# A change to a kernel

A Trainium2 kernel in raw Bass for eight cores. Each change is traced through the code before it is run; then its result is given, and at the end why.

## The inputs

From the reference program:

~~~python
D_MODEL = 2048
BATCH = 4
SEQ = 2048
DEPTH = 1
DA_HEADS = 8
DA_HEAD_DIM = 64
D_ATTN = DA_HEADS * 2 * DA_HEAD_DIM
ROPE_THETA = 500000.0
ROT_DIM = DA_HEAD_DIM // 4
Q_BLOCK = 128
D_CONV = 1024
CONV_WIDTH = 31
NORM_EPS = 1e-6
SUBLN_EPS = 1e-5
LN_EPS = 1e-5
SPLITS = (D_ATTN, D_ATTN, D_ATTN, D_ATTN, 2 * D_CONV, D_CONV, D_MODEL, D_MODEL)
D_IN = D_ATTN * 4 + 2 * D_CONV + D_CONV + 2 * D_MODEL
kernel_name = 'hybrid_diffattn_conformer_gated_merge'
def setup_inputs(seed: int = 0) -> dict:
    key = jax.random.key(seed)
    ks = jax.random.split(key, 20)
    f32 = jnp.float32
    L = DEPTH
    def nrm(k, shape, scale):
        return jax.random.normal(k, shape, f32) * scale
    return {
        'x': jax.random.normal(ks[0], (BATCH, SEQ, D_MODEL), f32),
        'norm_pre_w': 1.0 + nrm(ks[1], (L, D_MODEL), 0.01),
        'w_in': nrm(ks[2], (L, D_MODEL, D_IN), D_MODEL ** -0.5),
        'lambda_q1': nrm(ks[3], (L, DA_HEAD_DIM), 0.1),
        'lambda_k1': nrm(ks[4], (L, DA_HEAD_DIM), 0.1),
        'lambda_q2': nrm(ks[5], (L, DA_HEAD_DIM), 0.1),
        'lambda_k2': nrm(ks[6], (L, DA_HEAD_DIM), 0.1),
        'subln_w': 1.0 + nrm(ks[7], (L, 2 * DA_HEAD_DIM), 0.01),
        'w_o_attn': nrm(ks[8], (L, D_ATTN, D_MODEL), D_ATTN ** -0.5),
        'b_glu': nrm(ks[9], (L, 2 * D_CONV), 0.01),
        'w_dw': nrm(ks[10], (L, CONV_WIDTH, D_CONV), CONV_WIDTH ** -0.5),
        'b_dw': nrm(ks[11], (L, D_CONV), 0.01),
        'ln_g': 1.0 + nrm(ks[12], (L, D_CONV), 0.01),
        'ln_b': nrm(ks[13], (L, D_CONV), 0.01),
        'w_pw2': nrm(ks[14], (L, D_CONV, D_MODEL), D_CONV ** -0.5),
        'b_pw2': nrm(ks[15], (L, D_MODEL), 0.01),
        'w_out': nrm(ks[16], (L, D_MODEL, D_MODEL), D_MODEL ** -0.5),
        'norm_post_w': 1.0 + nrm(ks[17], (L, D_MODEL), 0.01),
    }
~~~

## The kernel

This version passes the check below. Parts that the changes do not touch are left out, as marked.

~~~python
import math
from contextlib import ExitStack
import numpy as np
import ml_dtypes
import concourse.bass as bass
import concourse.mybir as mybir
from concourse.bass_utils import run_bass_kernel_spmd
F32 = mybir.dt.float32
BF16 = mybir.dt.bfloat16
I32 = mybir.dt.int32
AF = mybir.ActivationFunctionType
ALU = mybir.AluOpType
AX = mybir.AxisListType
D = 2048
S = 2048
NB = 4
DIN = 11264
C_Q, C_K, C_V, C_ZA, C_GLU, C_ZC, C_GA, C_GC = 0, 1024, 2048, 3072, 4096, 6144, 7168, 9216
LAM_INIT = 0.8 - 0.6 * math.exp(-0.3 * 0)
ROPE_THETA = 500000.0
CF_BGLU, CF_BDW, CF_LNG, CF_LNB, CF_BPW2, CF_WPRE, CF_SUBLN, CF_N = 0, 16, 24, 32, 40, 56, 72, 200
CW_N = 512
CB_ID, CB_TRI, CB_P32, CB_N = 0, 128, 256, 288
class Trk:
    ENG = ('pe', 'act', 'dve', 'pool', 'sp')
    def __init__(self, nc, es, sem, dsem):
        self.nc = nc
        self.es = es
        self.sem = sem
        self.cnt = {k: 0 for k in self.ENG}
        self.seen = {k: {} for k in self.ENG}
        self.prog = {k: [] for k in self.ENG}
        self.lastw = {}
        self.readers = {}
        self.dsem = dsem
        self.dcnt = {}
        self.pe_dirty = False
    def _wait(self, e, key, val):
        if self.seen[e].get(key, 0) >= val:
            return
        if key == e and val > self.cnt[e]:
            return
        self.seen[e][key] = val
        self.prog[e].append(('wait', key, val))
    def _deps(self, e, reads, writes):
        best = {}
# ... lines 47 to 58 left out
    def _record(self, tok, reads, writes):
        for r in reads:
            lst = self.readers.setdefault(r, [])
            for i, (k, v) in enumerate(lst):
                if k == tok[0]:
                    lst[i] = (k, max(v, tok[1]))
                    break
            else:
                lst.append(tok)
        for w in writes:
            self.lastw[w] = tok
            self.readers[w] = []
    def op(self, e, fn, reads=(), writes=(), sig=True):
        self._deps(e, reads, writes)
        if sig:
            self.cnt[e] += 1
            tok = (e, self.cnt[e])
            if e == 'pe':
                self.pe_dirty = False
        else:
            tok = (e, self.cnt[e] + 1)
            if e == 'pe':
                self.pe_dirty = True
        self.prog[e].append(('op', fn, sig))
        self._record(tok, reads, writes)
        return tok
    def dma(self, e, out, in_, reads=(), writes=(), key=None):
        assert key is not None
        if key not in self.dsem:
            self.dsem[key] = self.es.enter_context(self.nc.semaphore("d%d" % len(self.dsem)))
        self._deps(e, reads, writes)
        self.dcnt[key] = self.dcnt.get(key, 0) + 16
        self.prog[e].append(('dma', (out, in_), key))
        tok = (key, self.dcnt[key])
        self._record(tok, reads, writes)
        return tok
    def handover(self, olds, news):
        best = {}
        for o in olds:
            tk = self.lastw.get(o)
            toks = list(self.readers.get(o, ()))
            if tk is not None:
                toks.append(tk)
            for k, v in toks:
                best[k] = max(best.get(k, 0), v)
        for n in news:
            merged = dict(best)
            for k, v in self.readers.get(n, ()):
                merged[k] = max(merged.get(k, 0), v)
            self.readers[n] = list(merged.items())
    def wait_all_dma(self, e, keys):
        for k in keys:
            self._wait(e, k, self.dcnt[k])
# ... lines 112 to 135 left out
    def run(self, e, eng):
        sem = self.sem[e]
        for it in self.prog[e]:
            if it[0] == 'wait':
                k = it[1]
                eng.wait_ge(self.sem[k] if k in self.sem else self.dsem[k], it[2])
            elif it[0] == 'op':
                ins = it[1](eng)
                if it[2]:
                    ins.then_inc(sem, 1)
            else:
                eng.dma_start(out=it[1][0], in_=it[1][1]).then_inc(self.dsem[it[2]], 16)
def emit(nc, half_d, progs):
    for t in progs:
        t.check()
    def run(e, eng):
        half = eng.value_load(half_d[0:1, 0:1])
        with eng.If(half < 1):
            progs[0].run(e, eng)
        with eng.Else():
            progs[1].run(e, eng)
    with nc.Block() as block:
        @block.tensor
        def _(eng):
            run('pe', eng)
        @block.scalar
        def _(eng):
            run('act', eng)
        @block.vector
        def _(eng):
            run('dve', eng)
        @block.gpsimd
        def _(eng):
            run('pool', eng)
        @block.sync
        def _(eng):
            run('sp', eng)
def panel_cols():
    def rng(c, n=256):
        return list(range(c, c + n))
    def dims(c, j):
        return [c + 64 * hc + 8 * jj + d for jj in (2 * j, 2 * j + 1) for hc in range(16) for d in range(8)]
    p = [rng(C_GLU + 128 * c, 128) + rng(C_GLU + 1024 + 128 * c, 128) for c in range(8)]
    p += [rng(C_ZA + 256 * g) for g in range(4)]
    p += [dims(C_Q, j) for j in range(4)] + [dims(C_K, j) for j in range(4)]
    p += [rng(C_V), rng(C_V + 256), rng(C_ZC), rng(C_V + 512), rng(C_V + 768), rng(C_ZC + 256), rng(C_ZC + 512), rng(C_ZC + 768)]
    for k in range(8):
        p += [rng(C_GA + 256 * k), rng(C_GC + 256 * k)]
    return p
P_GLU, P_ZA, P_Q0, P_Q, P_K0, P_K, P_F = 0, 8, 12, 13, 16, 17, 28
P_V = (20, 21, 23, 24)
P_ZC = (22, 25, 26, 27)
LAST = {0: 2, 1: 2, 2: 3}
ND = 144
# ... lines 190 to 229 left out
def build():
    nc = bass.Bass("TRN2", target_bir_lowering=False)
    def dram(name, shape, dt, kind="ExternalInput"):
        return nc.dram_tensor(name, shape, dt, kind=kind).ap()
    half_d = dram("half", [1, 1], I32)
    io = {"xf": dram("xf", [S * D], F32),
          "xr": dram("xr", [1152, D], F32),
          "wp": dram("wp", [44, 128, 4096], F32),
          "wop": dram("wop", [8, 128, 4096], F32),
# ... lines 239 to 249 left out
    with es:
        ps = es.enter_context(nc.psum_tensor("ps", [128, 4096], F32))[:, :]
        sem = {k: es.enter_context(nc.semaphore("s_" + k)) for k in Trk.ENG}
        dsem = {}
        progs = []
        for half in range(2):
            with ExitStack() as mem:
                t = Trk(nc, es, sem, dsem)
                program(nc, t, Half(half), io, ps, mem)
                progs.append(t)
        emit(nc, half_d, progs)
    return nc
class Bump:
    def __init__(self, base, at=0):
        self.base, self.at = base, at
    def bf(self, n):
        v = self.base[:, self.at // 2:self.at // 2 + n]
        self.at += 2 * n
        return v
    def f32(self, n):
        v = self.base[:, self.at // 2:self.at // 2 + 2 * n].bitcast(F32)
        self.at += 4 * n
        return v
    def skip(self, n):
        self.at += n
        return self
def program(nc, t, H, io, ps, mem):
    NO, NH, NU, NX, HALO, NT, NK = H.no, H.nh, H.nu, H.nx, H.halo, H.nt, H.nk
    XM, FM = max(n for _, n in H.xg), max(n for _, n in H.fg)
    NG = len(H.fg)
    KG = H.kg
    half = H.half
    def sb(name, cols, dt):
        return mem.enter_context(nc.sbuf_tensor("%s%d" % (name, half), [128, cols], dt))[:, :]
    hTo_a = sb("hTo", 16 * NH, BF16)
    hTx_a = sb("hTx", 16 * NX, BF16) if NX else None
    wring = sb("wring", 16384, BF16)
    zoz_a = sb("zoz", NT * 1024, BF16)
    uT_a = sb("uT", 8 * NU, BF16)
    R1 = sb("R1", NH, F32)
    cfs = sb("cfs", CF_N + 2 + 17, F32)
    cbs = sb("cbs", CB_N, BF16)
    small = sb("small", 600, F32)
    r1 = sb("r1", 48640 if half == 0 else 38336, BF16)
    hTo = hTo_a.rearrange("p (a n) -> p a n", a=16)
    hTx = hTx_a.rearrange("p (a n) -> p a n", a=16) if NX else None
    uT = uT_a.rearrange("p (c n) -> p c n", c=8)
    zoz = zoz_a.rearrange("p (i n) -> p i n", i=NT)
    ident = cbs[:, CB_ID:CB_ID + 128]
    tri = cbs[:, CB_TRI:CB_TRI + 128]
    p32 = cbs[:, CB_P32:CB_P32 + 32]
    bglu = cfs[:, CF_BGLU:CF_BGLU + 16]
    bdw = cfs[:, CF_BDW:CF_BDW + 8]
    lng = cfs[:, CF_LNG:CF_LNG + 8]
    lnb = cfs[:, CF_LNB:CF_LNB + 8]
    bpw2 = cfs[:, CF_BPW2:CF_BPW2 + 16]
    wpre = cfs[:, CF_WPRE:CF_WPRE + 16]
    sublnw = cfs[:, CF_SUBLN:CF_SUBLN + 128]
    eps6 = cfs[:, CF_N:CF_N + 1]
    eps5 = cfs[:, CF_N + 1:CF_N + 2]
    neglam = cfs[:, CF_N + 2:CF_N + 3]
    bpw2x = cfs[:, CF_N + 3:CF_N + 19]
    rgrp = small[:, 0:9].rearrange("p (g i) -> p g i", g=3)
    rcol = small[:, 16:32]
    nt_v, nt_i, nt_a, nt_b = (small[:, 64 + 16 * k:80 + 16 * k] for k in range(4))
    lamt = small[:, 128:136]
    ssq2 = small[:, 136:145]
    sq2 = small[:, 145:154]
    rstd2 = small[:, 154:163]
    rsv = small[:, 164:324].rearrange("p (k b c) -> p k b c", k=40, b=2)
    ssqh = small[:, 324:396].rearrange("p (h i) -> p h i", h=8)
    rstdh = small[:, 396:468].rearrange("p (h i) -> p h i", h=8)
    onesf = small[:, 468:596]
    def bank(b, n=512, off=0):
        return ps[:, 512 * b + off:512 * b + off + n]
    def bank_bf(b):
        return ps[:, 512 * b:512 * b + 512].bitcast(BF16)
    m = Bump(r1)
    So = m.f32(NH)
    Sx = m.f32(NX) if NX else None
    So_end = m.at
    u4 = m.bf(4 * NU).rearrange("p (j n) -> p j n", j=4)
    wdg = [m.bf(1024).rearrange("p (k n) -> p k n", k=32) for k in range(2)]
    ysq = m.f32(FM)
    md = Bump(r1)
    dgx = [md.f32(128) for k in range(9)] if NX else []
    mq = Bump(r1, So_end)
    xsq = [mq.f32(4 * XM) for k in range(2)]
    m.at = max(m.at, mq.at)
    z_at = m.at
    ta = [m.f32(XM) for k in range(2)]
    tg_b = [m.f32(XM) for k in range(2)]
    mz = Bump(r1, z_at)
    zat = [mz.f32(512) for k in range(2)]
    assert mz.at <= m.at
    dg = [m.f32(128) for k in range(3)]
    rx_at = m.at
    xso = [m.f32(4 * 160).rearrange("p (a n) -> p a n", a=4) for k in range(4)] if NX else []
    Rx = Bump(r1, rx_at).f32(NX) if NX else None
    xs_at = m.at
    s1 = m.f32(NO)
    s2 = m.f32(NO)
    yT = m.f32(8 * NO).rearrange("p (c n) -> p c n", c=8)
    mx = Bump(r1, xs_at)
    xs = [mx.f32(4 * XM) for k in range(7)]
    assert mx.at <= m.at
    cw = m.f32(CW_N)
    w4v = cw[:, 0:256].rearrange("p (c k) -> p c k", c=8)
    lamv = cw[:, 256:512]
    m = Bump(r1, So_end)
    csb = m.f32(2 * FM)
    crs = m.f32(2 * FM)
    rp = [m.f32(2 * FM) for k in range(2)]
    kst = [m.bf(FM) for k in range(4)]
    m = Bump(r1)
    KT = [m.bf(128 * NK) for k in range(2)]
    QT = [m.bf(NO) for k in range(2)]
    VA = [m.bf(NK * 260).rearrange("p (m h e) -> p m h e", m=NK, h=2) for k in range(2)]
    ET = [m.bf(1024).rearrange("p (c n) -> p c n", c=2) for k in range(3)]
    osb = [m.f32(128 * NT).rearrange("p (i n) -> p i n", i=NT) for k in range(2)]
    accs = [m.f32(520)[:, 0:516].rearrange("p (b c n) -> p b c n", b=2, c=2) for k in range(4)]
    t0s = m.f32(256).rearrange("p (b n) -> p b n", b=2)
# ... lines 372 to 389 left out
    me = Bump(hTo_a)
    xr = [me.f32(D) for k in range(2)]
    ost = [me.f32(D), me.f32(D) if half == 0 else m.f32(D)]
    mu = Bump(uT_a)
    junkG = mu.bf(D)
    wvs = mu.f32(D)
    def load_panel(k, slot):
        dst = wring[:, 4096 * slot:4096 * (slot + 1)]
        for c in range(4):
            t.dma('pool', dst[:, 1024 * c:1024 * (c + 1)], io["wp"][k, :, 1024 * c:1024 * (c + 1)],
                  writes=[('W', slot, c)], key=('Wk', slot, c))
    loaded = set()
    def load_upto(k):
        for n in range(k + 1):
            if n < P_F and n not in loaded:
                loaded.add(n)
                load_panel(n, n % 4)
    def panel(k):
        load_upto(LAST.get(k, k + 3))
        slot = k % 4
        return (wring[:, 4096 * slot:4096 * (slot + 1)].rearrange("p (a n) -> p a n", a=16),
                [('W', slot, c) for c in range(4)])
    t.dma('act', cfs[:, 0:CF_N], io["cf"], writes=['cf'], key='cf')
    t.dma('act', cbs, io["cb"], writes=['cb'], key='cb')
    t.op('dve', lambda e: e.memset(small[:, 0:468], 0.0), writes=['small'])
    t.op('dve', lambda e: e.memset(onesf, 1.0 / 1024), writes=['onesf'])
    t.op('dve', lambda e: e.memset(eps6, 1e-6), writes=['eps6'])
    t.op('dve', lambda e: e.memset(eps5, 1e-5), writes=['eps5'])
    def lam_setup():
        for k in range(2):
            lv = lamv[:, 128 * k:128 * k + 64]
            t.op('dve', lambda e, k=k, lv=lv: e.tensor_tensor(out=lv, in0=lv, in1=lamv[:, 128 * k + 64:128 * k + 128], op=ALU.mult),
                 reads=['cw'], writes=[('lj', k)])
            t.op('dve', lambda e, k=k, lv=lv: e.tensor_reduce(out=lamt[:, k:k + 1], in_=lv, axis=AX.X, op=ALU.add),
                 reads=[('lj', k), 'small'], writes=[('lam', k)])
        t.op('act', lambda e: e.activation(out=lamt[:, 2:4], in_=lamt[:, 0:2], func=AF.Exp), reads=[('lam', 0), ('lam', 1)], writes=['lam2'])
        t.op('dve', lambda e: e.scalar_tensor_tensor(out=neglam, in0=lamt[:, 3:4], scalar=-LAM_INIT, in1=lamt[:, 2:3],
                                                     op0=ALU.add, op1=ALU.subtract), reads=['lam2'], writes=['neglam'])
    def rsqrt_ops(out, src, n, scale, eps, rd, wr):
        v, ti, a, b = nt_v[:, 0:n], nt_i[:, 0:n], nt_a[:, 0:n], nt_b[:, 0:n]
        f = [lambda: t.op('dve', lambda e: e.tensor_scalar(out=v, in0=src, scalar1=scale, scalar2=eps, op0=ALU.mult, op1=ALU.add),
                          reads=rd + ['small'], writes=['nt_v']),
             lambda: t.op('dve', lambda e: e.tensor_scalar(out=ti.bitcast(I32), in0=v.bitcast(I32), scalar1=1, scalar2=None,
                                                           op0=ALU.logical_shift_right), reads=['nt_v', 'small'], writes=['nt_i']),
             lambda: t.op('dve', lambda e: e.tensor_scalar(out=b, in0=v, scalar1=-0.5, scalar2=None, op0=ALU.mult),
                          reads=['nt_v', 'small'], writes=['nt_b']),
             lambda: t.op('dve', lambda e: e.tensor_scalar(out=out.bitcast(I32), in0=ti.bitcast(I32), scalar1=-1.0, scalar2=float(0x5f3759df),
                                                           op0=ALU.mult, op1=ALU.add), reads=['nt_i', 'small'], writes=wr)]
        step = [lambda: t.op('dve', lambda e: e.tensor_tensor(out=a, in0=out, in1=out, op=ALU.mult), reads=wr + ['small'], writes=['nt_a']),
                lambda: t.op('dve', lambda e: e.tensor_tensor(out=a, in0=a, in1=b, op=ALU.mult), reads=['nt_a', 'nt_b'], writes=['nt_a']),
                lambda: t.op('dve', lambda e: e.scalar_tensor_tensor(out=out, in0=a, scalar=1.5, in1=out, op0=ALU.add, op1=ALU.mult),
                             reads=['nt_a'] + wr, writes=wr)]
        return f + 3 * step
    def rsqrt(*a):
        for f in rsqrt_ops(*a):
            f()
    def piece(base, c, n, q, k):
        at = (base + c) * D + 512 * n * q
        return io["xf"][at:at + 512 * n].rearrange("(p a n) -> p a n", p=128, a=4)
    def x_load(idx):
        g, q = divmod(idx, 4)
        c, n = H.xg[g]
        t.dma('sp', xs[idx % 8][:, :, 0:n], piece(0, c, n, q, idx), writes=[('xs', idx % 8)], key=('xs', idx % 8))
    def xt_load(idx):
        g, q = divmod(idx, 4)
        c, n = H.xtg[g]
        t.dma('sp', xso[idx % 4], piece(NH, c, n, q, idx), writes=[('xso', idx % 4)], key=('xso', idx % 4))
    def x_half(xv, nm, q, n, dst, hn):
        if q % 2 == 0:
            t.op('dve', lambda e: e.tensor_tensor(out=dst, in0=xv, in1=wpre[:, 4 * q:4 * q + 4].unsqueeze(2).to_broadcast([128, 4, n]), op=ALU.mult),
                 reads=[nm, 'cf'], writes=[hn])
        else:
            for a in range(4):
                t.op('act', lambda e, a=a: e.activation(out=dst[:, a, :], in_=xv[:, a, :], func=AF.Copy, scale=wpre[:, 4 * q + a:4 * q + a + 1]),
                     reads=[nm, 'cf'], writes=[hn])
    def x_sum(xv, nm, q, sv, sn):
        t.op('dve', lambda e: e.tensor_tensor(out=xv[:, 0:2, :], in0=xv[:, 0:2, :], in1=xv[:, 2:4, :], op=ALU.add), reads=[nm], writes=[nm])
        if q == 0:
            t.op('dve', lambda e: e.tensor_tensor(out=sv, in0=xv[:, 0, :], in1=xv[:, 1, :], op=ALU.add), reads=[nm], writes=[sn])
        else:
            t.op('dve', lambda e: e.tensor_tensor(out=sv, in0=sv, in1=xv[:, 0, :], op=ALU.add), reads=[nm, sn], writes=[sn])
            t.op('dve', lambda e: e.tensor_tensor(out=sv, in0=sv, in1=xv[:, 1, :], op=ALU.add), reads=[nm, sn], writes=[sn])
    def own_half(idx):
        g, q = divmod(idx, 4)
        c, n = H.xg[g]
        x_half(xs[idx % 8][:, :, 0:n], ('xs', idx % 8), q, n, hTo[:, 4 * q:4 * q + 4, c:c + n], ('hTo', g, q))
    def own_sq(idx):
        n = H.xg[idx // 4][1]
        t.op('act', lambda e: e.activation(out=xsq[idx % 2][:, :, 0:n], in_=xs[idx % 8][:, :, 0:n], func=AF.Square),
             reads=[('xs', idx % 8)], writes=[('xsq', idx % 2)])
    def own_sum(idx):
        g, q = divmod(idx, 4)
        c, n = H.xg[g]
        x_sum(xsq[idx % 2][:, :, 0:n], ('xsq', idx % 2), q, So[:, c:c + n], ('So', g))
    def oth_half(idx):
        k, q = divmod(idx, 4)
        c, n = H.xtg[k]
        xv, nm = xso[idx % 4], ('xso', idx % 4)
        x_half(xv, nm, q, n, hTx[:, 4 * q:4 * q + 4, c:c + n], ('hTx', k, q))
        t.op('act', lambda e: e.activation(out=xv, in_=xv, func=AF.Square), reads=[nm], writes=[nm])
    def oth_sum(idx):
        k, q = divmod(idx, 4)
        c, n = H.xtg[k]
        x_sum(xso[idx % 4], ('xso', idx % 4), q, Sx[:, c:c + n], ('Sx', k))
    def halo_copy():
        t.op('dve', lambda e: e.tensor_copy(out=hTx[:, :, NX - 32:NX], in_=hTo[:, :, 0:32]), reads=[('hTo', 0, q) for q in range(4)],
             writes=[('hTx', 7, q) for q in range(4)])
        t.op('dve', lambda e: e.tensor_copy(out=Sx[:, NX - 32:NX], in_=So[:, 0:32]), reads=[('So', 0)], writes=[('Sx', 7)])
    own_res = [('hTo', g, q) for g in range(3) for q in range(4)]
    oth_res = [('hTx', k, q) for k in range(8) for q in range(4)] if NX else []
    own_r = [('R1', g) for g in range(3)]
    def sum_cols(srcs, rd):
        for i, sv in enumerate(srcs):
            t.op('pe', lambda e, i=i, sv=sv: e.matmul(bank(6, 1, i), lhsT=sv, rhs=onesf[:, 0:1], start=True, stop=True),
                 reads=['onesf'] + rd, writes=[('ps', 6)], sig=(i == len(srcs) - 1))
    def tiles_of(g):
        c, n = H.xg[g]
        return [c, c + 128, c + n - 128]
    def own_sums(g):
        sum_cols([So[:, c:c + 128] for c in tiles_of(g)], [('So', g)])
        rsqrt(rgrp[:, g, :], bank(6, 3), 3, 1024.0 / D, 1e-6, [('ps', 6)], [('rgrp', g)])
        for i in range(3):
            t.op('dve', lambda e, i=i: e.tensor_scalar(out=dg[i], in0=ident, scalar1=rgrp[:, g, i:i + 1], scalar2=1024.0, op0=ALU.mult, op1=ALU.mult),
                 reads=['cb', ('rgrp', g)], writes=[('dg', i)])
    def own_factors(g):
        c0, n = H.xg[g]
        for i, c in enumerate(tiles_of(g)):
            t.op('pe', lambda e, i=i, c=c: e.matmul(bank(7, 128, c - c0), lhsT=onesf, rhs=dg[i], start=True, stop=True),
                 reads=['onesf', ('dg', i)], writes=[('ps', 7)])
        t.op('act', lambda e: e.activation(out=R1[:, c0:c0 + n], in_=bank(7, n), func=AF.Copy), reads=[('ps', 7)], writes=[('R1', g)])
    def own_cols():
        sum_cols([So[:, HALO + 128 * i:HALO + 128 * i + 128] for i in range(NT)], [('So', g) for g in range(3)])
        rsqrt(rcol[:, NX // 128:NK], bank(6, NT), NT, 1024.0 / D, 1e-6, [('ps', 6)], ['rcolo'])
    def oth_sums():
        sum_cols([Sx[:, 128 * i:128 * i + 128] for i in range(9)], [('Sx', k) for k in range(8)])
        rsqrt(rcol[:, 0:9], bank(6, 9), 9, 1024.0 / D, 1e-6, [('ps', 6)], ['rcolx'])
    def oth_factors():
        for i in range(9):
            t.op('dve', lambda e, i=i: e.tensor_scalar(out=dgx[i], in0=ident, scalar1=rcol[:, i:i + 1], scalar2=1024.0, op0=ALU.mult, op1=ALU.mult),
                 reads=['cb', 'rcolx'], writes=[('dgx', i)])
    def oth_spread():
        for g in range(3):
            b = 7 - g
            for i in range(3):
                t.op('pe', lambda e, i=i, g=g, b=b: e.matmul(bank(b, 128, 128 * i), lhsT=onesf, rhs=dgx[3 * g + i], start=True, stop=True),
                     reads=['onesf', ('dgx', 3 * g + i)], writes=[('ps', b)], sig=(i == 2))
            t.op('act', lambda e, g=g, b=b: e.activation(out=Rx[:, 384 * g:384 * g + 384], in_=bank(b, 384), func=AF.Copy),
                 reads=[('ps', b)], writes=[('Rx', g)])
    gpar = {}
    def glu_mm(cc, g):
        w, rw = panel(P_GLU + cc)
        c, n = H.xg[g]
        par = len(gpar) % 2
        gpar[cc, g] = par
        for x in (1, 0):
            for dc in range(16):
                t.op('pe', lambda e, dc=dc, x=x: e.matmul(
                    bank(2 * par + x, n), lhsT=w[:, dc, 128 * x:128 * x + 128], rhs=hTo[:, dc, c:c + n],
                    start=(dc == 0), stop=(dc == 15)), reads=[rw[dc // 4], ('hTo', g, dc // 4)], writes=[('ps', 2 * par + x)], sig=(dc == 15))
    def glu_ev(cc, g):
        par = gpar[cc, g]
# ... lines 551 to 565 left out
    def shift_load(cc):
        v = io["usc"][cc].rearrange("(j c) n -> c j n", j=4)
        for i in range(4):
            tok = t.dma('sp', u4[32 * i:32 * i + 32, :, 0:NU - 3], v[:, :, i:i + NU - 3], reads=[('usc', cc)], writes=[('u4', i)], key='u4')
        for i in range(4):
            t.lastw[('u4', i)] = tok
    def wd_build(cc):
        t.op('dve', lambda e: e.tensor_tensor(
            out=wdg[cc % 2], in0=p32.unsqueeze(1).to_broadcast([128, 32, 32]),
            in1=w4v[:, cc, :].unsqueeze(2).to_broadcast([128, 32, 32]), op=ALU.mult),
            reads=['cb', 'cw'], writes=[('wdg', cc % 2)])
    ccnt = [0]
    def conv(cc):
        rd = [('wdg', cc % 2)] + [('u4', i) for i in range(4)]
# ... lines 580 to 611 left out
        def banks(b):
            return ps[:, 512 * b:512 * (b + NG)].rearrange("p (g n) -> p g n", g=NG)[:, :, 0:FM]
        def grp(v):
            return v.rearrange("p (g n) -> p g n", g=NG)
# ... lines 616 to 620 left out
    def stats_end():
        t.op('dve', lambda e: e.reciprocal(out=s2, in_=s2), reads=all_s2, writes=all_s2)
    def ln_epi(cc):
        yn = [('yT', cc, g) for g in range(NG)]
        t.op('dve', lambda e: e.tensor_tensor(out=yT[:, cc, :], in0=yT[:, cc, :], in1=s1, op=ALU.subtract), reads=yn + all_s1, writes=yn)
        t.op('dve', lambda e: e.tensor_tensor(out=yT[:, cc, :], in0=yT[:, cc, :], in1=s2, op=ALU.mult), reads=yn + all_s2, writes=yn)
        t.op('act', lambda e: e.activation(out=uT[:, cc, 32:NU], in_=yT[:, cc, :], func=AF.Silu, scale=lng[:, cc:cc + 1], bias=lnb[:, cc:cc + 1]),
             reads=yn + ['cf'], writes=[('uT', cc, g) for g in range(3)] + [('u2T', cc, g) for g in range(NG)])
    class Banks:
        def __init__(self, ids):
            self.ids, self.n = ids, 0
        def take(self):
            self.n += 1
            return self.ids[(self.n - 1) % len(self.ids)]
    def tok_tile(kt):
        if kt < NX // 128:
            return (lambda dc: hTx[:, dc, 128 * kt:128 * kt + 128]), oth_res
        c = HALO + 128 * kt - NX
        return (lambda dc: hTo[:, dc, c:c + 128]), own_res
    def proj_chunks(pk, tiles, box, banks, evac):
        def pc(c):
            if c == 0:
                box['b'] = banks.take()
                box['w'], box['rw'] = panel(pk)
            b, w = box['b'], box['w']
            x = c // 2
            get, rd = tok_tile(tiles[x])
            for dc in range(8 * (c % 2), 8 * (c % 2) + 8):
                t.op('pe', lambda e, dc=dc: e.matmul(bank(b, 256, 256 * x), lhsT=get(dc), rhs=w[:, dc, :], start=(dc == 0), stop=(dc == 15)),
                     reads=[box['rw'][dc // 4]] + rd, writes=[('ps', b)], sig=(dc == 15 and x == len(tiles) - 1))
            if c == 2 * len(tiles) - 1:
                evac(b)
        return [lambda c=c: pc(c) for c in range(2 * len(tiles))]
    def units(n0, n1):
        return [list(range(k, min(k + 2, n1))) for k in range(n0, n1, 2)]
# ... lines 656 to 676 left out
    def moving(g):
        c, n, t0, own = KG[g]
        if own:
            return (lambda dc: hTo[:, dc, c:c + n]), own_res, R1[:, c:c + n], own_r
        return (lambda dc: hTx[:, dc, c:c + n]), oth_res, Rx[:, c:c + n], [('Rx', c // 384)]
    def chunk_mm(pk, ci, g, b):
        w, rw = panel(pk)
        get, rd, _, _ = moving(g)
        n = KG[g][1]
        for dc in range(16):
            t.op('pe', lambda e, dc=dc: e.matmul(bank(b, n), lhsT=w[:, dc, 128 * ci:128 * ci + 128], rhs=get(dc), start=(dc == 0), stop=(dc == 15)),
                 reads=[rw[dc // 4]] + rd, writes=[('ps', b)], sig=(dc == 15))
    def chunk_out(isq, j, g, fill):
        k = kcnt[0] % 4
        kcnt[0] += 1
        c, n, t0, own = KG[g]
        at = t0 - H.first if isq else t0
        fill(kst[k][:, 0:n], ('kst', k))
        t.dma('sp', (qsw if isq else ksw)[j][:, :, at:at + n], kst[k][:, 0:n], reads=[('kst', k)],
              writes=[('qs' if isq else 'ks', j, g)], key=('kst', k))
    def kq_plain(pk, isq, jp, ci, g, banks):
        b = banks.take()
        chunk_mm(pk, ci, g, b)
        _, _, rv, rn = moving(g)
        n = KG[g][1]
        chunk_out(isq, 2 * jp + ci, g, lambda o, nm: t.op(
            'dve', lambda e: e.tensor_tensor(out=o, in0=bank(b, n), in1=rv, op=ALU.mult), reads=[('ps', b)] + rn, writes=[nm]))
    def pair2(v, n):
        return v[:, 0:2 * n].rearrange("p (a n) -> p a n", a=2)
    def cs_load(g):
        n = KG[g][1]
        t.dma('sp', csb[:, 0:2 * n], io["cst"][g, :, 0:2 * n], writes=['csb'], key='csb')
    def cs_scale(g):
        n = KG[g][1]
        _, _, rv, rn = moving(g)
        t.op('dve', lambda e: e.tensor_tensor(out=pair2(crs, n), in0=pair2(csb, n), in1=rv.unsqueeze(1).to_broadcast([128, 2, n]), op=ALU.mult),
             reads=['csb'] + rn, writes=['crs'])
# ... lines 714 to 722 left out
        rd = [('rp', 0), ('rp', 1)]
# ... lines 724 to 727 left out
    def load_head(h):
        t.dma('sp', KT[h % 2], io["ks"][h, :, 0:128 * NK], reads=[('ks', j, g) for j in range(8) for g in range(len(KG))], writes=[('KT', h % 2)], key=('KT', h % 2))
        t.dma('sp', QT[h % 2], io["qs"][h, :, 0:NO], reads=[('qs', j, g) for j in range(8) for g in range(NG)], writes=[('QT', h % 2)], key=('QT', h % 2))
# ... lines 731 to 733 left out
        def evac(b):
            vcnt[0] += 1
            for x, kt in enumerate(tiles):
                sv = bank(b, 256, 256 * x).rearrange("p (h e) -> p h e", h=2)
                dv = VA[slot][:, kt, :, 0:128]
                rc = rcol[:, kt:kt + 1]
                if half == 0 or vcnt[0] % 2:
                    t.op('act', lambda e, sv=sv, dv=dv, rc=rc: e.activation(out=dv, in_=sv, func=AF.Copy, scale=rc),
                         reads=[('ps', b), 'rcolo', 'rcolx'], writes=[('VA', slot, kt)])
                else:
                    t.op('dve', lambda e, sv=sv, dv=dv, rc=rc: e.tensor_scalar(out=dv, in0=sv, scalar1=rc, scalar2=None, op0=ALU.mult),
                         reads=[('ps', b), 'rcolo', 'rcolx'], writes=[('VA', slot, kt)])
        return proj_chunks(P_V[g], tiles, {}, banks, evac)
    pairs = [(h,) + st for h in range(8) for st in H.steps()]
    NS = len(H.slots)
# ... lines 749 to 753 left out
        rd = [('KT', hp), ('QT', hp)]
# ... lines 755 to 761 left out
        src = ps[:, 512 * pb:512 * pb + 1024].rearrange("p (c n) -> p c n", c=2)[:, :, 0:w]
# ... lines 763 to 787 left out
    def run_late(n):
        for _ in range(min(n, len(late))):
            late.pop(0)[1]()
# ... lines 791 to 797 left out
        src = ps[:, 2048:2048 + 512 * nq].rearrange("p (b c n) -> p b c n", b=nq, c=2)[:, :, :, 0:129]
# ... lines 799 to 820 left out
            def scaled(i):
                v = zoz[:, i, 128 * h:128 * h + 128]
                t.op('dve', lambda e: e.scalar_tensor_tensor(out=v, in0=ob[:, i, :], scalar=rstdh[:, h, i:i + 1], in1=v,
                                                             op0=ALU.mult, op1=ALU.mult),
                     reads=[('osb', h % 2, i), ('rstdh', h), ('oz', i, h)], writes=[('oz', i, h)])
                if i == NT - 1:
                    oz_done.add(h)
# ... lines 828 to 882 left out
    def wait_for(e, names):
        t._deps(e, names, [])
    def own_run(i):
        own_half(i)
        own_sq(i)
        if i % 4:
            own_sum(i - 1)
        if i % 4 == 3:
            own_sum(i)
# ... lines 892 to 894 left out
    load_upto(0)
    wait_for('sp', [('W', 0, 1)])
    for i in range(4, 8):
        x_load(i)
    wait_for('pool', [('xs', 5)])
    load_upto(2)
    for i in range(4):
        own_run(i)
    wait_for('sp', [('W', 2, 1)])
    for i in range(4):
        x_load(8 + i)
# ... lines 906 to 916 left out
    if NX:
        wait_for('sp', [('xs', 2)])
        for i in range(4):
            xt_load(i)
# ... lines 921 to 951 left out
    NP = 4 * len(H.xtg)
    def oth_run():
        if nx[0] > 0:
            oth_sum(nx[0] - 1)
            if nx[0] + 3 < NP:
                xt_load(nx[0] + 3)
        if nx[0] < NP:
            oth_half(nx[0])
        nx[0] += 1
    glu_ev(2, 2)
    nc_ = [0]
    def next_conv():
        c = nc_[0]
        nc_[0] += 1
        conv(c)
        if c + 1 < 8:
            shift_load(c + 1)
            wd_build(c + 1)
# ... lines 970 to 980 left out
    t.handover([('xs', 7)], [('oz', i, h) for i in range(NT) for h in range(8)])
    t.handover([('ta', 0), ('ta', 1), ('tg', 0), ('tg', 1)], [('zat', 0), ('zat', 1)])
    zb = Banks([0, 1, 2, 3])
    own_units = units(NX // 128, NK)
# ... lines 985 to 995 left out
    kqbuf = ['csb', 'crs', ('rp', 0), ('rp', 1)] + [('kst', k) for k in range(4)]
    t.handover(phase1, kqbuf)
    cs_load(0)
    stats()
    kb = Banks(list(range(8)))
    epi = [0]
    def next_epi():
        if epi[0] < 8:
            ln_epi(epi[0])
            epi[0] += 1
# ... lines 1006 to 1018 left out
    if NX:
        assert nx[0] == NP + 1
        oth_sums()
        t.handover([('So', k) for k in range(3)] + [('Sx', k) for k in range(8)], [('dgx', k) for k in range(9)])
        t.handover([('xso', k) for k in range(4)], [('Rx', k) for k in range(3)])
        oth_factors()
    for g in range(len(KG)):
# ... lines 1026 to 1037 left out
    attbuf = [('KT', 0), ('KT', 1), ('QT', 0), ('QT', 1), ('Vone', 0), ('Vone', 1)] + [('VA', k, u) for k in range(2) for u in range(NK)] \
        + [('ET', k) for k in range(3)] + [('osb', p, i) for p in range(2) for i in range(NT)] + [('accs', k) for k in range(4)] \
        + ['t0s', ('zt', 0), ('zt', 1), 'zs']
    t.handover(phase0 + phase1 + lnbuf + kqbuf + [('Rx', k) for k in range(3)], attbuf)
    load_head(0)
    load_head(1)
# ... lines 1044 to 1052 left out
    for g in range(4):
# ... lines 1054 to 1061 left out
        else:
            t.handover(oth_res + lnbuf + ['cw', ('lj', 0), ('lj', 1)], ozT_all + [('wop', 0)] + ([('wop', 1)] if NX else []))
        if g != 1:
            turns = [f for h in range(6) for f in oz_turns(h, fb)]
# ... lines 1066 to 1086 left out
    def f_load(n):
        load_panel(P_F + n, n % 4)
    def wop_load(pi):
        t.dma('pool', wopb[pi % 2].rearrange("p w a n -> p (w a n)"), io["wop"][pi], writes=[('wop', pi % 2)], key=('wop', pi % 2))
    def woutA_load(q4):
        t.dma('pool', woutA[:, 4 * q4:4 * q4 + 4, :].rearrange("p a n -> p (a n)"), io["wout"][q4], writes=[('woutA', q4)], key=('woutA', q4))
    def woutB_load(q4):
        t.dma('pool', wring[:, 4096 * q4:4096 * (q4 + 1)], io["wout"][4 + q4],
              writes=[('W', q4, c) for c in range(4)], key=('woutB', q4))
    f_load(0)
    f_load(1)
    wop_load(0)
    f_load(2)
    f_load(3)
    t.handover(attbuf, [('mT', n, g) for n in range(16) for g in range(NG)] + [('woutA', q) for q in range(4)] + [('ost', 1, 0), ('ost', 1, 1)])
    def f_begin():
        tb = Banks([6, 7, 4, 5])
        for h in (6, 7):
            for f in oz_turns(h, tb):
                f()
        t.handover([('oz', i, h) for i in range(NT) for h in range(8)], ['sga', 'sgc', 'f1', 'f2'] + ([] if NX else [('wop', 1)]))
        wop_load(1)
    it = 0
    for pi in range(8):
# ... lines 1111 to 1114 left out
        for ci in range(2):
            nch = pi * 2 + ci
            cs = slice(128 * ci, 128 * ci + 128)
            for tg, (c0, n) in enumerate(H.fg):
                b0 = 4 * (it % 2)
                it += 1
                o = [bank(b0 + k, n) for k in range(4)]
                for k, w, slot in ((0, wga, sa), (1, wgc, sc)):
                    for dc in range(16):
                        t.op('pe', lambda e, dc=dc, k=k, w=w, o=o, cs=cs, c0=c0, n=n: e.matmul(
                            o[k], lhsT=w[:, dc, cs], rhs=hTo[:, dc, HALO + c0:HALO + c0 + n], start=(dc == 0), stop=(dc == 15)),
                            reads=[('W', slot, dc // 4)] + own_res, writes=[('ps', b0 + k)], sig=(dc == 15))
                for fc in range(8):
                    t.op('pe', lambda e, fc=fc, o=o, wsl=wsl, cs=cs, c0=c0, n=n: e.matmul(
                        o[3], lhsT=wsl[:, 1, fc, cs], rhs=uT[:, fc, 32 + c0:32 + c0 + n], start=(fc == 0), stop=(fc == 7)),
                        reads=[('wop', pi % 2)] + [('u2T', c, tg) for c in range(8)], writes=[('ps', b0 + 3)], sig=(fc == 7))
                if it == 1:
                    f_begin()
                for fc in range(8):
                    t.op('pe', lambda e, fc=fc, o=o, wsl=wsl, cs=cs, c0=c0, n=n: e.matmul(
                        o[2], lhsT=wsl[:, 0, fc, cs], rhs=ozT[:, fc, c0:c0 + n], start=(fc == 0), stop=(fc == 7)),
                        reads=[('wop', pi % 2)] + ozT_all, writes=[('ps', b0 + 2)], sig=(fc == 7))
                Rg = R1[:, HALO + c0:HALO + c0 + n]
                for k, sg, nm in ((0, sga[:, 0:n], 'sga'), (1, sgc[:, 0:n], 'sgc')):
                    t.op('dve', lambda e, k=k, sg=sg, o=o, Rg=Rg: e.tensor_tensor(out=sg, in0=o[k], in1=Rg, op=ALU.mult),
                         reads=[('ps', b0 + k)] + own_r, writes=[nm])
                    t.op('act', lambda e, sg=sg: e.activation(out=sg, in_=sg, func=AF.Sigmoid), reads=[nm], writes=[nm])
                f1v, f2v, sgav, sgcv = (v[:, 0:n] for v in (f1, f2, sga, sgc))
                t.op('dve', lambda e, o=o, f1v=f1v, sgav=sgav: e.tensor_tensor(out=f1v, in0=o[2], in1=sgav, op=ALU.mult),
                     reads=[('ps', b0 + 2), 'sga'], writes=['f1'])
                t.op('dve', lambda e, o=o, f2v=f2v, sgcv=sgcv, nch=nch: e.scalar_tensor_tensor(out=f2v, in0=o[3], scalar=bpw2x[:, nch:nch + 1], in1=sgcv,
                                                                                             op0=ALU.add, op1=ALU.mult),
                     reads=[('ps', b0 + 3), 'sgc', 'bpw2x'], writes=['f2'])
                t.op('dve', lambda e, nch=nch, c0=c0, n=n, f1v=f1v, f2v=f2v: e.scalar_tensor_tensor(
                    out=mT[:, nch, c0:c0 + n], in0=f2v, scalar=0.5, in1=f1v, op0=ALU.mult, op1=ALU.add),
                    reads=['f1', 'f2'], writes=[('mT', nch, tg)])
        for n in (2 * pi + 4, 2 * pi + 5):
            if n < 16:
                f_load(n)
        if pi + 2 < 8:
            wop_load(pi + 2)
        if 2 <= pi < 6:
            woutA_load(pi - 2)
        if pi == 6:
            woutB_load(0)
            woutB_load(1)
    woutB_load(2)
    woutB_load(3)
    woutB = wring.rearrange("p (a n) -> p a n", a=16)
    t.handover(own_res, [('xr', 0), ('xr', 1)] + [('ost', p, hh) for p in range(2 if half == 0 else 1) for hh in range(2)])
    t.handover([('u2T', c, g) for c in range(8) for g in range(NG)] + [('uT', c, g) for c in range(8) for g in range(3)], ['junkG', 'wvs'])
    def g_mm(i, npn):
        b = 4 * (i % 2) + npn
        c0 = (npn % 2) * 512
        mres = [('mT', tg) for tg, (c, n) in enumerate(H.fg) if c < 128 * i + 128 and c + n > 128 * i]
        for dc in range(16):
            wsrc = woutA if npn < 2 else woutB
            wres = [('woutA', dc // 4)] if npn < 2 else [('W', dc // 4, c) for c in range(4)]
            t.op('pe', lambda e, dc=dc, wsrc=wsrc: e.matmul(
                bank(b), lhsT=mT[:, dc, i * 128:(i + 1) * 128], rhs=wsrc[:, dc, c0:c0 + 512], start=(dc == 0), stop=(dc == 15)),
                reads=wres + [('mT', dc, tg) for _, tg in mres], writes=[('ps', b)], sig=(dc == 15))
    def g_load(i):
        t.dma('sp', xr[i % 2], io["xr"][128 * i:128 * i + 128, :], writes=[('xr', i % 2)], key=('xr', i % 2))
    def g_out(i):
        par = i % 2
        b0 = 4 * par
        pall = ps[:, 512 * b0:512 * b0 + 2048]
        pres = [('ps', b0 + k) for k in range(4)]
        t.op('act', lambda e: e.activation(out=junkG, in_=pall, func=AF.Square, accum_out=ssq2[:, i:i + 1]),
             reads=pres + ['small'], writes=['junkG', ('ssq2', i)])
        t.op('act', lambda e: e.activation(out=sq2[:, i:i + 1], in_=ssq2[:, i:i + 1], func=AF.Sqrt, scale=1.0 / D, bias=eps6),
             reads=[('ssq2', i), 'eps6'], writes=[('sq2', i)])
        t.op('dve', lambda e: e.reciprocal(out=rstd2[:, i:i + 1], in_=sq2[:, i:i + 1]), reads=[('sq2', i)], writes=[('rstd2', i)])
        for hh in range(2):
            c0 = 1024 * hh
            ph = [('ps', b0 + 2 * hh), ('ps', b0 + 2 * hh + 1)]
            ov = ost[par][:, c0:c0 + 1024]
            t.op('dve', lambda e, c0=c0, ov=ov: e.scalar_tensor_tensor(
                out=ov, in0=pall[:, c0:c0 + 1024], scalar=rstd2[:, i:i + 1], in1=wvs[:, c0:c0 + 1024],
                op0=ALU.mult, op1=ALU.mult), reads=ph + [('rstd2', i), 'wvs'], writes=[('ost', par, hh)])
            t.op('dve', lambda e, c0=c0, ov=ov: e.tensor_tensor(out=ov, in0=ov, in1=xr[par][:, c0:c0 + 1024], op=ALU.add),
                 reads=[('xr', par), ('ost', par, hh)], writes=[('ost', par, hh)])
            t.dma('sp', io["out"][i * 128:(i + 1) * 128, c0:c0 + 1024], ov, reads=[('ost', par, hh)], key=('out', par, hh))
    t.dma('sp', wvs, io["wvec"], writes=['wvs'], key='wvs')
    g_load(0)
    g_load(1)
    for i, npn in ((0, 0), (0, 1), (1, 0), (1, 1), (0, 2), (0, 3)):
        g_mm(i, npn)
    g_out(0)
    g_mm(1, 2)
    g_mm(1, 3)
    g_load(2)
    g_out(1)
    for i in range(2, NT):
        for npn in range(4):
            g_mm(i, npn)
        if i + 1 < NT:
            g_load(i + 1)
        g_out(i)
    t.wait_all_dma('sp', [('out', p, hh) for p in range(2) for hh in range(2)])
def host_consts(inputs, H):
    cf = np.zeros((128, CF_N), np.float32)
    inv = (ROPE_THETA ** (-np.arange(0, 16, 2, dtype=np.float64) / 16)).astype(np.float32)
    cst = np.zeros((5, 128, 896), np.float32)
    for g, (c, n, t0, own) in enumerate(H.kg):
        pos = np.arange(t0, t0 + n).astype(np.float32)
        ang = (pos[:, None] * inv[None, :]).astype(np.float32).astype(np.float64)
        cs = np.stack([np.cos(ang), np.sin(ang)]).astype(np.float32)
        cst[g, :, 0:2 * n] = np.tile(cs.transpose(2, 0, 1), (16, 1, 1)).reshape(128, 2 * n)
    cf[:, CF_BGLU:CF_BGLU + 16] = inputs['b_glu'][0].reshape(16, 128).T
    cf[:, CF_BDW:CF_BDW + 8] = inputs['b_dw'][0].reshape(8, 128).T
    cf[:, CF_LNG:CF_LNG + 8] = inputs['ln_g'][0].reshape(8, 128).T
    cf[:, CF_LNB:CF_LNB + 8] = inputs['ln_b'][0].reshape(8, 128).T
    cf[:, CF_BPW2:CF_BPW2 + 16] = inputs['b_pw2'][0].reshape(16, 128).T
    cf[:, CF_WPRE:CF_WPRE + 16] = inputs['norm_pre_w'][0].reshape(16, 128).T
    cf[:, CF_SUBLN:CF_SUBLN + 128] = inputs['subln_w'][0][None, :]
    cw = np.zeros((128, CW_N), np.float32)
    wpad = np.zeros((32, 1024), np.float32)
    wpad[1:] = inputs['w_dw'][0]
    cw[:, 0:256] = wpad.reshape(8, 4, 8, 4, 32).transpose(1, 4, 2, 3, 0).reshape(128, 256)
    lam = np.concatenate([inputs['lambda_q1'][0], inputs['lambda_k1'][0], inputs['lambda_q2'][0], inputs['lambda_k2'][0]])
    cw[:, 256:512] = lam[None, :]
    cb = np.zeros((128, CB_N), np.float32)
    cb[:, CB_ID:CB_ID + 128] = np.eye(128)
    cb[:, CB_TRI:CB_TRI + 128] = np.arange(128)[:, None] <= np.arange(128)[None, :]
    cb[:, CB_P32:CB_P32 + 32] = np.tile(np.eye(32), (4, 1))
    return cf, cw, cb.astype(ml_dtypes.bfloat16), cst
def feature_major(x, groups):
    out = []
    for c, n in groups:
        v = x[c:c + n].reshape(n, 4, 4, 128).transpose(1, 3, 2, 0)
        out.append(np.ascontiguousarray(v).reshape(-1))
    return np.concatenate(out)
def make_in_maps(inputs):
    x = np.asarray(inputs['x'], np.float32)
    w3 = np.asarray(inputs['w_in'], np.float32)[0].reshape(16, 128, DIN)
    wp = np.empty((44, 128, 4096), np.float32)
    for k, cols in enumerate(panel_cols()):
        wp[k] = w3[:, :, cols].transpose(1, 0, 2).reshape(128, 4096)
    w_o = np.asarray(inputs['w_o_attn'], np.float32)[0].reshape(8, 128, 8, 256)
    w_p = np.asarray(inputs['w_pw2'], np.float32)[0].reshape(8, 128, 8, 256)
    wop = np.ascontiguousarray(np.stack([w_o, w_p]).transpose(3, 2, 0, 1, 4)).reshape(8, 128, 4096)
    wo = np.asarray(inputs['w_out'], np.float32)[0].reshape(4, 4, 128, 2, 1024)
    wout = np.ascontiguousarray(wo.transpose(3, 0, 2, 1, 4)).reshape(8, 128, 4096)
    wvec = np.empty((128, D), np.float32)
# ... lines 1260 to 1262 left out
    for core in range(8):
        b = core // 2
        H = Half(core % 2)
# ... lines 1266 to 1269 left out
        if H.nx:
            oth = feature_major(x[b], H.xtg)
            xf[own.size:own.size + oth.size] = oth
        xr = np.zeros((1152, D), np.float32)
        xr[0:H.no] = x[b, H.first:H.first + H.no]
        cf, cw, cb, cst = host_consts(npin, H)
        maps.append({"half": np.full((1, 1), H.half, np.int32), "xf": xf, "xr": xr, "wp": wp, "wop": wop, "wout": wout,
                     "cf": cf, "cw": cw, "cb": cb, "cst": cst, "wvec": wvec})
    return maps
def kernel(**inputs):
    nc = build()
    maps = make_in_maps(inputs)
    res = run_bass_kernel_spmd(nc, maps, core_ids=list(range(8)))
    out = np.empty((NB, S, D), np.float32)
    for core in range(8):
        H = Half(core % 2)
        out[core // 2, H.first:H.first + H.no] = np.asarray(res.results[core]["out"], np.float32)[0:H.no]
    return out
~~~

## The check

Each version is built for the chip and then run in the instruction-level simulator with its race detector on. The run must end, and the outputs must be finite and agree with the reference within bounds. A version can fail by a data race, a semaphore race, a deadlock, NaN or inf, wrong values, a read of memory that it has not written, or a refusal by the build. The simulator fills memory that was never written with NaN and refuses most reads of bytes that still belong to an earlier tile.

## Change 1, to the kernel above

~~~diff
--- before.py
+++ after.py
@@ -320,6 +320,7 @@
     ssqh = small[:, 324:396].rearrange("p (h i) -> p h i", h=8)
     rstdh = small[:, 396:468].rearrange("p (h i) -> p h i", h=8)
     onesf = small[:, 468:596]
+    ssq4 = small[:, 596:600]
     def bank(b, n=512, off=0):
         return ps[:, 512 * b + off:512 * b + off + n]
     def bank_bf(b):
@@ -1175,6 +1176,14 @@
                 reads=wres + [('mT', dc, tg) for _, tg in mres], writes=[('ps', b)], sig=(dc == 15))
     def g_load(i):
         t.dma('sp', xr[i % 2], io["xr"][128 * i:128 * i + 128, :], writes=[('xr', i % 2)], key=('xr', i % 2))
+    def g_square(i, b, k, n=1):
+        src = ps[:, 512 * b:512 * (b + n)]
+        t.op('act', lambda e: e.activation(out=junkG[:, 0:512 * n], in_=src, func=AF.Square, accum_out=ssq4[:, k:k + 1]),
+             reads=[('ps', b + x) for x in range(n)] + ['small'], writes=['junkG', ('ssq4', k)])
+    def g_root(i, rd):
+        t.op('act', lambda e: e.activation(out=sq2[:, i:i + 1], in_=ssq2[:, i:i + 1], func=AF.Sqrt, scale=1.0 / D, bias=eps6),
+             reads=[('ssq2', i), 'eps6'], writes=[('sq2', i)])
+        t.op('dve', lambda e: e.reciprocal(out=rstd2[:, i:i + 1], in_=sq2[:, i:i + 1]), reads=[('sq2', i)], writes=[('rstd2', i)])
     def g_out(i):
         par = i % 2
         b0 = 4 * par
@@ -1182,9 +1191,7 @@
         pres = [('ps', b0 + k) for k in range(4)]
         t.op('act', lambda e: e.activation(out=junkG, in_=pall, func=AF.Square, accum_out=ssq2[:, i:i + 1]),
              reads=pres + ['small'], writes=['junkG', ('ssq2', i)])
-        t.op('act', lambda e: e.activation(out=sq2[:, i:i + 1], in_=ssq2[:, i:i + 1], func=AF.Sqrt, scale=1.0 / D, bias=eps6),
-             reads=[('ssq2', i), 'eps6'], writes=[('sq2', i)])
-        t.op('dve', lambda e: e.reciprocal(out=rstd2[:, i:i + 1], in_=sq2[:, i:i + 1]), reads=[('sq2', i)], writes=[('rstd2', i)])
+        g_root(i, pres)
         for hh in range(2):
             c0 = 1024 * hh
             ph = [('ps', b0 + 2 * hh), ('ps', b0 + 2 * hh + 1)]
@@ -1195,6 +1202,26 @@
             t.op('dve', lambda e, c0=c0, ov=ov: e.tensor_tensor(out=ov, in0=ov, in1=xr[par][:, c0:c0 + 1024], op=ALU.add),
                  reads=[('xr', par), ('ost', par, hh)], writes=[('ost', par, hh)])
             t.dma('sp', io["out"][i * 128:(i + 1) * 128, c0:c0 + 1024], ov, reads=[('ost', par, hh)], key=('out', par, hh))
+    def g_last(i):
+        par = i % 2
+        b0 = 4 * par
+        t.handover([('ost', par, hh) for hh in range(2)], [('ol', k) for k in range(4)])
+        def ov(k):
+            return ost[par][:, 512 * k:512 * k + 512]
+        for k in range(4):
+            g_mm(i, k)
+            g_square(i, b0 + k, k)
+            if k == 3:
+                t.op('dve', lambda e: e.tensor_reduce(out=ssq2[:, i:i + 1], in_=ssq4, axis=AX.X, op=ALU.add),
+                     reads=[('ssq4', x) for x in range(4)] + ['small'], writes=[('ssq2', i)])
+            t.op('dve', lambda e, k=k: e.tensor_tensor(out=ov(k), in0=bank(b0 + k), in1=wvs[:, 512 * k:512 * k + 512], op=ALU.mult),
+                 reads=[('ps', b0 + k), 'wvs'], writes=[('ol', k)])
+        g_root(i, [])
+        for k in range(4):
+            t.op('dve', lambda e, k=k: e.scalar_tensor_tensor(
+                out=ov(k), in0=ov(k), scalar=rstd2[:, i:i + 1], in1=xr[par][:, 512 * k:512 * k + 512], op0=ALU.mult, op1=ALU.add),
+                reads=[('xr', par), ('ol', k), ('rstd2', i)], writes=[('ol', k)])
+            t.dma(('sp', 'act')[k % 2], io["out"][i * 128:(i + 1) * 128, 512 * k:512 * k + 512], ov(k), reads=[('ol', k)], key=('outl', k))
     t.dma('sp', wvs, io["wvec"], writes=['wvs'], key='wvs')
     g_load(0)
     g_load(1)
@@ -1205,13 +1232,13 @@
     g_mm(1, 3)
     g_load(2)
     g_out(1)
-    for i in range(2, NT):
+    for i in range(2, NT - 1):
         for npn in range(4):
             g_mm(i, npn)
-        if i + 1 < NT:
-            g_load(i + 1)
+        g_load(i + 1)
         g_out(i)
-    t.wait_all_dma('sp', [('out', p, hh) for p in range(2) for hh in range(2)])
+    g_last(NT - 1)
+    t.wait_all_dma('sp', [('out', p, hh) for p in range(2) for hh in range(2)] + [('outl', k) for k in range(4)])
 def host_consts(inputs, H):
     cf = np.zeros((128, CF_N), np.float32)
     inv = (ROPE_THETA ** (-np.arange(0, 16, 2, dtype=np.float64) / 16)).astype(np.float32)
~~~

### Trace

1. The diff, hunk by hunk.
- Hunk 1: new view `ssq4 = small[:, 596:600]`, four fp32 columns.
- Hunk 2: `g_square` (ACT Square of one PSUM bank into `junkG[:, 0:512]`, accumulator into `ssq4[:, k]`) and `g_root` (the old Sqrt and reciprocal, moved).
- Hunk 3: `g_out` calls `g_root(i, pres)`.
- Hunk 4: `g_last(i)`: handover `ost` to `('ol', k)`; per bank k a `g_mm`, an ACT Square, a DVE multiply by `wvs`; a reduce into `ssq2`; four final DVE ops; four stores on sp/act with new keys `('outl', k)`.
- Hunk 5: the loop ends at `NT - 1`, then `g_last(NT - 1)`; the final wait adds the `outl` keys.

2. Hunks 1 to 3, shapes. `small` has 600 columns and `onesf` ends at 596, so `ssq4` is in bounds and overlaps nothing. `g_root` repeats the removed lines with the same read and write names, and `rd` is unused, so `g_out` emits what it emitted before.

3. Are the bytes of `ssq4` written before they are read? The memset is `small[:, 0:468]`; `onesf` covers 468:596. Columns 596:600 get no memset, whereas `ssq2` (136:145) does. The first writer of `ssq4[:, k]` is `accum_out` in `g_square`. The Trainium skill, "ScalarE activation tables: per-element evaluation and per-set limits", says the accumulator output sums the fp32 results along the free dimension into the engine's own accumulator. That makes the destination an output; whether its old content is ever added in, the Trainium skill does not say. All four columns are written (k = 0..3) before the reduce at k = 3, which reads `('ssq4', x)` for all x. A NaN from unwritten bytes stays a small open possibility.

4. Loop indices. Taking NT = 9 (`ssq2` has 9 columns, `xr` 1152 rows) as the larger case: the loop runs i = 2..7, `g_load(i + 1)` loads tiles 3..8, and `g_last(8)` has par 0, b0 = 0, banks 0..3. For an even NT the last tile has par 1, banks 4..7. The old guard `i + 1 < NT` holds on every remaining trip. `Half.__init__` is left out, so NT per half is not confirmed. `g_load(NT - 1)` writes `('xr', par)`, and the final DVE ops name it as a read, so they wait for that DMA.

5. Bank reuse by `g_mm(i, k)`. It writes `('ps', 4*par + k)`, last read by the Square and the two DVE ops of `g_out(i - 2)`. Those are recorded as readers, and the matmuls name the bank as a write. This is the write-after-read case that `_deps` serves throughout; its body, lines 47 to 58, is left out. `sig=(dc == 15)` gives the token on which readers wait.

6. The two readers of one bank in `g_last`. Trip k = 0, par 0:
- PE: 16 matmuls into bank 0, token (pe, n).
- ACT: `g_square`, `in_=src` = `ps[:, 0:512]`, `reads=[('ps', 0), 'small']`, `writes=['junkG', ('ssq4', 0)]`.
- DVE: `tensor_tensor(out=ov(0), in0=bank(0), in1=wvs[:, 0:512])`, `reads=[('ps', 0), 'wvs']`, `writes=[('ol', 0)]`.
Does anything order the DVE read after the ACT read? The DVE op names nothing that the Square writes: neither `junkG` nor `('ssq4', 0)`. Their only common name is `('ps', 0)`, a read in both. The printed `_record` appends each to `readers` and leaves `lastw` at the PE token, so both are released by (pe, n).

7. What ordered the same pair before. In `g_out` the DVE op on `pall[:, c0:c0 + 1024]` reads `('rstd2', i)`, which comes from the reciprocal, from `('sq2', i)`, from the Sqrt, from `('ssq2', i)`, written by the Square that read the banks. That chain put every DVE read of those banks after ACT's. In `g_last` the multiply by `wvs` stands before `g_root`, and the chain no longer covers it.

8. Neighbours on DVE, in case an earlier wait covers it.
- k = 0: the previous DVE ops belong to `g_out(i - 1)`; their latest ACT wait is on the Sqrt of tile i - 1, older than the Square of bank 0. The handover adds the `ost` tokens (DVE writes, `out` DMAs), none from ACT.
- k = 1: the previous DVE op is the k = 0 multiply; no ACT wait. ACT reads bank 1 while DVE may read bank 1.
- k = 2: the same, on bank 2.
- k = 3: the `tensor_reduce` comes first and waits on `('ssq4', 3)`, so DVE has seen all four Squares complete before it touches bank 3. This trip is ordered.
Trips 0, 1 and 2 have no ACT-to-DVE edge in the printed lines.

9. Is read against read a fault here? The Trainium skill, "PSUM — Partial Sum Buffer", states that any two different engines on the same bank and quadrant at once collide, a ScalarE read with a VectorE read included, and that colliding readers mostly get wrong data. Both ops span all 128 partitions and all 512 columns of the same bank and start off the same PE increment. The check counts a PSUM bank conflict as a race. One caveat: lines 47 to 58 of `_deps` are unseen, so any special handling of `ps` names there cannot be read; the printed code gives reads no ordering against reads.

10. `junkG` and the reduce. Successive Squares write `junkG` under one name, so they chain on ACT. `ssq2[:, i]` is written by the reduce and read by the Sqrt under `('ssq2', i)`. The sum of four bank sums equals the earlier sum over 2048 columns.

11. `ost` reuse. `handover` merges the last writers and readers of `('ost', par, hh)`, the `('out', par, hh)` DMA tokens of tile i - 2 among them, into `readers[('ol', k)]`. The first write of `ov(k)` therefore waits for those stores. The four `ov(k)` ranges are disjoint, 512 columns each.

12. Values and operands. Old: (ps · rstd) · wvs + xr. New: (ps · wvs) · rstd + xr, equal up to fp32 rounding. The multiply has one PSUM input; the final op has SBUF inputs starting at partition 0. The stores are fp32 to fp32 on sp and act, with no cast. Each `outl` semaphore serves one DMA, counts to 16, and sp waits for all four. Four more semaphores are taken, shared by both halves through `dsem`; the total cannot be formed from the printed lines.

13. Weighing. Indices, handover, stores and arithmetic close. The unzeroed `ssq4` is only a possible NaN and would surface later, at the reduce. The unordered ACT and DVE reads of banks b0, b0 + 1 and b0 + 2 lack an edge on every schedule and come first, at trip k = 0 of `g_last`. The forecast is a failure by a PSUM bank conflict between the Square and the multiply by `wvs`.

Verdict before the run: it fails with a data race (chance of passing: 36 in 100).

### Result

The version failed with a data race.

~~~text
PsumBankConflict: PSUM bank conflict (core 0): DVE READ(ps) and the earlier Activation READ(ps) both use PSUM bank 0, partitions 0-31, and nothing orders them: the earlier instruction is Activation instruction #485 and engine DVE is only synchronized with Activation instructions through #484.
Prior Instruction I-19837 : ACT Activation out=[dt.bfloat16@uT0_set:[[9472, 128], [1, 512]], dt.float32@small0_set+596:[[600, 128], [1, 1]]] in=[dt.float32@ps_set:[[4096, 128], [1, 512]], 0, 1, 0] func=ActivationFunctionType.Square  update:S[s_act]++1
Current Instruction I-23709 : DVE TensorTensor out=[dt.float32@hTo0_set+4096:[[9216, 128], [1, 512]]] in=[dt.float32@ps_set:[[4096, 128], [1, 512]], dt.float32@uT0_set+1024:[[4736, 128], [1, 512]]] op=AluOpType.mult  update:S[s_dve]++1
  F
~~~

## Trying a fix

Steps 6 to 9 found it: Activation #485 is the Square of trip k = 0 (accumulator at `small0_set+596`), the DVE TensorTensor the multiply by `wvs`, synchronized through #484 only, both in bank 0. The multiply must read `('ssq4', k)`, covering all four trips.

~~~diff
--- before.py
+++ after.py
@@ -1216,5 +1216,5 @@
                      reads=[('ssq4', x) for x in range(4)] + ['small'], writes=[('ssq2', i)])
             t.op('dve', lambda e, k=k: e.tensor_tensor(out=ov(k), in0=bank(b0 + k), in1=wvs[:, 512 * k:512 * k + 512], op=ALU.mult),
-                 reads=[('ps', b0 + k), 'wvs'], writes=[('ol', k)])
+                 reads=[('ps', b0 + k), ('ssq4', k), 'wvs'], writes=[('ol', k)])
         g_root(i, [])
         for k in range(4):
~~~

The multiply of each trip now waits for the Square that wrote `('ssq4', k)`, so ACT and DVE reads of one bank are ordered. The wait closes no cycle, since no Square needs a result of its own tile's multiplies. No memory or semaphore is added. What remains is a fault hidden so far: the unzeroed columns 596:600, the `ost` handover, or a left-out rule of `t.check()`. These weigh little. Chance of passing: 90 in 100.

The patched version passed the check.

The run confirms the added name; it was not run on a chip. The wait that a read name brings comes from `_deps`, whose body is left out; the passing run bears it out. This name is not the only possible cure: a Square that waited for the multiply would also keep the two reads apart. The patch cures the fault and gives up an overlap of the Square and the multiply on banks `b0` to `b0 + 2`, which the bank rule forbids. On trip 3 it adds no wait, since the `tensor_reduce` has already waited for `('ssq4', 3)`. The forecast's doubts about columns 596:600, the handover and the left-out `t.check()` did not come true in the simulator.

## Why change 1 failed

The rule is in the Trainium skill, "PSUM — Partial Sum Buffer": two different engines must not touch one bank and quadrant at once, reads against reads included. Before the change, `('rstd2', i)` in `g_out` led every DVE bank read back to the Square.

A chip could be harmed too, wherever the two reads overlap in time: for that case the skill page reports the collision error with status 1004 and mostly wrong data for colliding readers.

The trace in hindsight. Steps 6 to 9 decided it and hold. Steps 5 and 9 rested on the left-out `_deps`; the message shows that it adds no wait between these two reads. Step 4 guessed NT = 9; bank 0 on core 0 fits par 0. Step 3's doubt about unzeroed `ssq4` is settled for the simulator only, since the patched version has the same unzeroed columns and passed. Step 12's semaphore count is settled: the build went through. Step 8's trips k = 1 and 2 go unreported, the run stopping at bank 0.

To carry over. When a change moves an access to a PSUM bank and another engine also accesses the same quadrant of that bank, reads included, check that something still orders the two, in either direction. A shared read name alone gave no order in this tracker, and two such reads collide if they overlap in time.
